# A change to a kernel

A Trainium2 kernel in Tile for eight cores. Each change is traced through the code before it is run; then its result is given, and at the end why.

## The reference

~~~python
import math
import jax, jax.numpy as jnp
from jax import lax
import numpy as np
D_MODEL = 1024
BATCH = 1
SEQ = 1024
DEPTH = 1
CHUNK = 64
Q_BLOCK = 128
EPS = 1e-6
D_MIX = D_MODEL
CONV_W = D_MIX // 4
CONV_K = 3
DIFF_HEADS = 4
DIFF_DH = D_MIX // 16
DIFF_DV = 2 * DIFF_DH
DIFF_W = DIFF_HEADS * DIFF_DV
GLA_HEADS = 4
GLA_DK = D_MIX // 16
GLA_DV = D_MIX // 16
GLA_W = GLA_HEADS * GLA_DV
GLA_RANK = 16
GLA_TAU = 16.0
D_FF = 4 * D_MODEL
SIZES = (CONV_W, CONV_W, CONV_W,
         DIFF_HEADS * 2 * DIFF_DH, DIFF_HEADS * 2 * DIFF_DH, DIFF_W,
         GLA_HEADS * GLA_DK, GLA_HEADS * GLA_DK, GLA_W, GLA_W, GLA_RANK)
D_IN = sum(SIZES)
SPLITS = tuple(int(s) for s in np.cumsum(SIZES)[:-1])
kernel_name = 'hybrid_conv_diffattn_gla_block'
def rms_norm(x, g):
    xf = x.astype(jnp.float32)
    y = xf * lax.rsqrt(jnp.mean(jnp.square(xf), axis=-1, keepdims=True) + EPS)
    return (y * g.astype(jnp.float32)).astype(x.dtype)
def short_conv(u, b_gate, c_gate, w):
    z = c_gate * u
    y = lax.conv_general_dilated(z, w.astype(z.dtype)[:, None, :], window_strides=(1,),
                                 padding=[(CONV_K - 1, 0)],
                                 dimension_numbers=('NWC', 'WIO', 'NWC'),
                                 feature_group_count=CONV_W)
    return b_gate * y
def diff_attention(q, k, v, q_g, k_g, lam, sub_g, lam_init):
    bsz, seq = q.shape[0], q.shape[1]
    q = rms_norm(q, q_g).astype(jnp.float32) * (DIFF_DH ** -0.5)
    k = rms_norm(k, k_g).astype(jnp.float32)
    v = v.astype(jnp.float32)
    nb = seq // Q_BLOCK
    qb = jnp.moveaxis(q.reshape(bsz, nb, Q_BLOCK, DIFF_HEADS, 2, DIFF_DH), 1, 0)
    pos = jnp.arange(seq)
    key_chunk = pos // CHUNK
    slopes = jnp.asarray([2.0 ** (-8.0 * (h + 1) / DIFF_HEADS) for h in range(DIFF_HEADS)],
                         dtype=jnp.float32)
    def block(args):
        q_blk, i = args
        tq = i * Q_BLOCK + jnp.arange(Q_BLOCK)
        dist = jnp.abs(tq[:, None] - pos[None, :]).astype(jnp.float32)
        visible = key_chunk[None, :] <= (tq // CHUNK)[:, None]
        bias = jnp.where(visible[None], -slopes[:, None, None] * dist[None], -jnp.inf)
        s = jnp.einsum('bqhcd,bkhcd->bchqk', q_blk, k) + bias
        p = jax.nn.softmax(s, axis=-1)
        a = p[:, 0] - lam * p[:, 1]
        return jnp.einsum('bhqk,bkhe->bqhe', a, v)
    o = lax.map(block, (qb, jnp.arange(nb)))
    o = jnp.moveaxis(o, 0, 1).reshape(bsz, seq, DIFF_HEADS, DIFF_DV)
    return rms_norm(o, sub_g) * (1.0 - lam_init)
def gla(q, k, v, g_out, a_lr, a_w, a_b, norm_g):
    bsz, seq = q.shape[0], q.shape[1]
    nc = seq // CHUNK
    shp_k = (bsz, nc, CHUNK, GLA_HEADS, GLA_DK)
    log_a = jax.nn.log_sigmoid((a_lr @ a_w + a_b).astype(jnp.float32)) / GLA_TAU
    b = jnp.cumsum(log_a.reshape(shp_k), axis=2)
    b_last = b[:, :, -1]
    qf = q.astype(jnp.float32).reshape(shp_k) * (GLA_DK ** -0.5)
    kf = k.astype(jnp.float32).reshape(shp_k)
    vf = v.astype(jnp.float32).reshape(bsz, nc, CHUNK, GLA_HEADS, GLA_DV)
    q_in = qf * jnp.exp(b)
    k_in = kf * jnp.exp(-b)
    k_end = kf * jnp.exp(b_last[:, :, None] - b)
    causal = jnp.tril(jnp.ones((CHUNK, CHUNK), dtype=bool))
    att = jnp.where(causal, jnp.einsum('bcthd,bcshd->bchts', q_in, k_in), 0.0)
    o_intra = jnp.einsum('bchts,bcshe->bcthe', att, vf)
    kv = jnp.einsum('bcshd,bcshe->bchde', k_end, vf)
    def step(state, inp):
        dec, kv_c = inp
        return dec[..., None] * state + kv_c, state
    s0 = jnp.zeros((bsz, GLA_HEADS, GLA_DK, GLA_DV), jnp.float32)
    _, s_prev = lax.scan(step, s0, (jnp.moveaxis(jnp.exp(b_last), 1, 0), jnp.moveaxis(kv, 1, 0)))
    o_inter = jnp.einsum('bcthd,bchde->bcthe', q_in, jnp.moveaxis(s_prev, 0, 1))
    o = (o_intra + o_inter).reshape(bsz, seq, GLA_HEADS, GLA_DV)
    o = rms_norm(o, norm_g).reshape(bsz, seq, GLA_W)
    return o * jax.nn.silu(g_out.astype(jnp.float32))
def setup_float32(seed: int = 0) -> dict:
    key = jax.random.key(0)
    ks = jax.random.split(key, 15)
    def nrm(k, shape, scale):
        return jax.random.normal(k, shape, jnp.float32) * scale
    return {
        'x': nrm(ks[0], (BATCH, SEQ, D_MODEL), 1.0),
        'ln1_g': 1.0 + nrm(ks[1], (DEPTH, D_MODEL), 0.02),
        'w_in': nrm(ks[2], (DEPTH, D_MODEL, D_IN), D_MODEL ** -0.5),
        'conv_w': nrm(ks[3], (DEPTH, CONV_K, CONV_W), CONV_K ** -0.5),
        'q_norm_g': 1.0 + nrm(ks[4], (DEPTH, DIFF_DH), 0.02),
        'k_norm_g': 1.0 + nrm(ks[5], (DEPTH, DIFF_DH), 0.02),
        'diff_lambda': nrm(ks[6], (DEPTH, 4, DIFF_DH), 0.1),
        'diff_subln_g': 1.0 + nrm(ks[7], (DEPTH, DIFF_DV), 0.02),
        'gla_alpha_w': nrm(ks[8], (DEPTH, GLA_RANK, GLA_HEADS * GLA_DK), GLA_RANK ** -0.5),
        'gla_alpha_b': nrm(ks[9], (DEPTH, GLA_HEADS * GLA_DK), 0.01),
        'gla_norm_g': 1.0 + nrm(ks[10], (DEPTH, GLA_DV), 0.02),
        'w_out': nrm(ks[11], (DEPTH, D_MIX, D_MODEL), D_MIX ** -0.5),
        'ln2_g': 1.0 + nrm(ks[12], (DEPTH, D_MODEL), 0.02),
        'w_mlp1': nrm(ks[13], (DEPTH, D_MODEL, D_FF), D_MODEL ** -0.5),
        'w_mlp2': nrm(ks[14], (DEPTH, D_FF, D_MODEL), D_FF ** -0.5),
    }
def reference_float32(x, ln1_g, w_in, conv_w, q_norm_g, k_norm_g, diff_lambda, diff_subln_g,
              gla_alpha_w, gla_alpha_b, gla_norm_g, w_out, ln2_g, w_mlp1, w_mlp2):
    bsz, seq = x.shape[0], x.shape[1]
    for l in range(DEPTH):
        h = rms_norm(x, ln1_g[l])
        z = h @ w_in[l]
        (u, c_b, c_c, d_q, d_k, d_v, g_q, g_k, g_v, g_g, g_a) = jnp.split(z, SPLITS, axis=-1)
        y_conv = short_conv(u, c_b, c_c, conv_w[l])
        lam_init = 0.8 - 0.6 * math.exp(-0.3 * l)
        lp = diff_lambda[l].astype(jnp.float32)
        lam = jnp.exp(jnp.sum(lp[0] * lp[1])) - jnp.exp(jnp.sum(lp[2] * lp[3])) + lam_init
        y_diff = diff_attention(d_q.reshape(bsz, seq, DIFF_HEADS, 2, DIFF_DH),
                                d_k.reshape(bsz, seq, DIFF_HEADS, 2, DIFF_DH),
                                d_v.reshape(bsz, seq, DIFF_HEADS, DIFF_DV),
                                q_norm_g[l], k_norm_g[l], lam, diff_subln_g[l], lam_init)
        y_gla = gla(g_q, g_k, g_v, g_g, g_a, gla_alpha_w[l], gla_alpha_b[l], gla_norm_g[l])
        y = jnp.concatenate([y_conv.astype(x.dtype),
                             y_diff.reshape(bsz, seq, DIFF_W).astype(x.dtype),
                             y_gla.astype(x.dtype)], axis=-1)
        x = x + y @ w_out[l]
        h2 = rms_norm(x, ln2_g[l])
        x = x + jnp.square(jax.nn.relu(h2 @ w_mlp1[l])) @ w_mlp2[l]
    return x
_drawn_inputs = setup_float32
def setup_float32(seed=0):
    import zlib
    import numpy as np
    out = dict(_drawn_inputs(seed))
    spreads = {}
    factors = {'q_norm_g': 7.083,
     'k_norm_g': 6.072,
     'diff_subln_g': 5.63,
     'gla_alpha_b': 8.0,
     'gla_norm_g': 8.0,
     'ln2_g': 3.605}
    for name, (base, spread) in spreads.items():
        noise = np.random.default_rng([zlib.crc32(name.encode()), seed]).standard_normal(out[name].shape)
        drawn = base * np.exp(spread * noise) if base else spread * noise
        out[name] = __import__('jax').numpy.asarray(drawn.astype(out[name].dtype))
    for name, factor in factors.items():
        out[name] = (out[name] * factor).astype(out[name].dtype)
    return out
def setup_inputs():
    return {k: jnp.asarray(v).astype(jnp.bfloat16) for k, v in setup_float32(0).items()}
def reference(**inputs):
    out = reference_float32(**{k: v.astype(jnp.float32) for k, v in inputs.items()})
    return jax.tree.map(lambda v: v.astype(jnp.bfloat16), out)
~~~

## The kernel

This version passes the check below. Parts that the changes do not touch are left out, as marked.

~~~python
import ml_dtypes
import numpy as np
import concourse.bass as bass
from concourse import mybir
BF = mybir.dt.bfloat16
F32 = mybir.dt.float32
F32R = mybir.dt.float32r
ACTF = mybir.ActivationFunctionType
ALU = mybir.AluOpType
# ... lines 10 to 15 stand in the diff
        "gla_alpha_w": (None, None, ("core_a", "core_b")),
        "gla_alpha_b": (None, ("core_a", "core_b")),
    }
# ... lines 19 to 28 stand in the diff
        slope = 2.0 ** (-2.0 * (c // 2 + 1))
        q, k = p[:, None], p[None, :]
        d = np.where(k > q, -2.0 * slope * (k - q), 0.0)
        d = np.where((k // 64) > (q // 64), -30000.0, d)
# ... lines 33 to 36 left out
def kernel(tc, ins, outs):
# ... lines 38 to 43 left out
    w_in = ins["w_in"][0].rearrange("(k p) f -> p k f", p=128)
    w_out = ins["w_out"][0].rearrange("(k p) f -> p k f", p=128)
    w1d = ins["w_mlp1"][0].rearrange("(k p) f -> p k f", p=128)
    w2d = ins["w_mlp2"][0].rearrange("(k p) f -> p k f", p=128)
    xr = x.rearrange("(t p) d -> p t d", p=128)
# ... lines 49 to 52 left out
    with sb_cm as sb, ov_cm as ov, psa_cm as psa, pss_cm as pss:
        def bank(shape, dt=F32):
            return psa.tile(shape, dt, tag="a", name="pa")
        def bank2(shape=(128, 1024), dt=F32):
            return pss.tile(list(shape), dt, tag="s", name="ps")
        wo = sb.tile([128, 8, 1024], BF, name="wo")
        w1 = sb.tile([128, 8, 4096], BF, name="w1")
# ... lines 60 to 107 stand in the diff
            xown = sb.tile([128, 1024], BF, name="xown")
            nc.sync.dma_start(out=lamb[:], in_=ins["diff_lambda"][0].rearrange("(o a) b -> o a b", o=1).to_broadcast([128, 4, 64]))
            nc.sync.dma_start(out=gd[:, 0:1], in_=ins["diff_subln_g"][0].rearrange("(p o) -> p o", o=1))
            nc.sync.dma_start(out=gd[0:64, 1:2], in_=ins["gla_norm_g"][0].rearrange("(p o) -> p o", o=1))
# ... lines 112 to 121 left out
            nc.vector.memset(onesb[:], 1.0)
            epst = sb.tile([128, 1], F32, name="epst")
# ... lines 124 to 135 stand in the diff
            vv = pa.tile([128, 8], F32, name="vv")
            lnv = pa.tile([128, 8], F32, name="lnv")
# ... lines 138 to 145 stand in the diff
            SA = sb.tile([128, 8, 96], BF, name="SA")
# ... lines 147 to 157 stand in the diff
            kin = pa.tile([64, 1024], BF, name="kin")
            kt = pa.tile([128, 8, 64], BF, name="kt")
            att = pa.tile([128, 8, 128], BF, name="att")
            sc0 = pa.tile([64, 32, 16], F32, name="sc0")
# ... lines 162 to 164 left out
            def gb(n, k0=0, k1=8):
                return g1[:, k0:k1].unsqueeze(2).to_broadcast([128, k1 - k0, n])
            T = {}
            def tr(i):
# ... lines 169 to 172 left out
                dst = xT[:, :, i * 128:(i + 1) * 128]
# ... lines 174 to 177 left out
            def stat(i):
                junk = wk.tile([128, 1024], BF, tag="junk", name="junk")
                nc.scalar.activation(out=junk[:], in_=X[i // 2][:, i % 2, :], func=ACTF.Square, accum_out=ss[:, i:i + 1])
            def rstd(n):
                s4 = slice(4 * n, 4 * n + 4)
                nc.vector.tensor_scalar(out=vv[:, s4], in0=ss[:, s4], scalar1=1.0 / 1024, scalar2=EPS, op0=ALU.mult, op1=ALU.add)
                nc.scalar.activation(out=lnv[:, s4], in_=vv[:, s4], func=ACTF.Ln)
# ... lines 185 to 191 stand in the diff
            def qk_mm(n):
                ps = bank([128, 512])
                T["qk", n] = ps
# ... lines 195 to 210 left out
            def qk_out(n):
                ps, rs = T["qk", n], T["rs"]
                nc.vector.scalar_tensor_tensor(out=kaug[0:64, half(n)], in0=ps[64:128, :], scalar=gqk[64:128, 0:1],
                                               in1=rs[64:128, :], op0=ALU.mult, op1=ALU.mult)
                nc.vector.tensor_tensor(out=qaug[0:64, half(n)], in0=ps[0:64, :], in1=rs[0:64, :], op=ALU.mult)
            def rbc(n):
# ... lines 217 to 249 stand in the diff
                pos = 0
                while pos < i * 128:
                    w = min(512, i * 128 - pos)
                    nc.tensor.matmul(S[:, pos:pos + w], lhsT=qs, rhs=kaug[:, pos:pos + w], start=True, stop=True)
# ... lines 254 to 259 left out
            def maxrow(n):
                mr = bank([1, 512])
                for a in range(4):
# ... lines 263 to 269 stand in the diff
                q1 = (n + 1) * 512
                S = bank2()
# ... lines 272 to 289 left out
            def pv(i):
                n = i // 4
                O = bank([128, 129])
                for j in range(i + 1):
                    P, off, qlo = PT[(n, j)]
                    a = off + i * 128 - qlo
                    nc.tensor.matmul(O[:], lhsT=P[:, a:a + 128], rhs=V[:, j, 1:130], start=(j == 0), stop=(j == i))
                rl = wk.tile([128, 1], F32, tag="rl", bufs=2, name="rl")
                nc.vector.reciprocal(out=rl[:], in_=O[:, 0:1])
                nc.vector.tensor_scalar(out=SD[:, i, :], in0=O[:, 1:129], scalar1=rl[:, 0:1], scalar2=None, op0=ALU.mult)
# ... lines 300 to 306 stand in the diff
                nc.scalar.activation(out=e1[:], in_=alf, func=ACTF.Abs)
                nc.vector.tensor_scalar(out=mn[:], in0=alf, scalar1=0.0, scalar2=None, op0=ALU.min)
                nc.scalar.activation(out=e1[:], in_=e1[:], func=ACTF.Exp, scale=-1.0)
                nc.scalar.activation(out=e1[:], in_=e1[:], func=ACTF.Ln, bias=1.0)
                T["e1"], T["mn"] = e1, mn
            def alpha_out():
                nc.vector.tensor_tensor(out=la[:].rearrange("p a b -> p (a b)"), in0=T["mn"][:], in1=T["e1"][:], op=ALU.subtract)
            def cums():
                bT = bank2()
# ... lines 316 to 323 stand in the diff
                    nc.tensor.transpose(kt_p[:, i, :], kin[:, i * 128:(i + 1) * 128], common[0:64, 0:64])
                nc.vector.tensor_copy(out=kt[:], in_=kt_p[:])
            def gatt():
                ap_ = bank2()
                for i in range(8):
                    nc.tensor.matmul(ap_[:, i * 128:(i + 1) * 128], lhsT=kin[:, i * 128:(i + 1) * 128],
                                     rhs=qin[:, i * 128:(i + 1) * 128], start=True, stop=True)
# ... lines 331 to 343 left out
            def gout():
                og = bank([128, 8, 32])
                for i in range(8):
                    nc.tensor.matmul(og[:, i, :], lhsT=att[:, i, :], rhs=V[:, i, 130:162], start=True, stop=False)
                    for c in range(2):
                        nc.tensor.matmul(og[64 * c:64 * c + 64, i, :], lhsT=qin[:, i * 128 + 64 * c:i * 128 + 64 * c + 64],
                                         rhs=Sb[:, 2 * i + c, :], start=False, stop=True)
# ... lines 351 to 359 stand in the diff
                ge = wk.tile([128, 8, 32], F32, tag="ge", name="ge")
                nc.gpsimd.tensor_scalar(out=gc[:], in0=V[:, :, 162:194], scalar1=-80.0, scalar2=None, op0=ALU.max)
                nc.scalar.activation(out=ge[:], in_=gc[:], func=ACTF.Exp, scale=-1.0)
# ... lines 363 to 377 stand in the diff
                nc.vector.memset(epst[:], EPS)
# ... lines 379 to 392 stand in the diff
                tr(1)
                nc.vector.tensor_tensor(out=wt[:], in0=wqk[:], in1=gb(128), op=ALU.mult)
                nc.vector.tensor_copy(out=wqh[:], in_=wt[:])
                tr(2)
                nc.vector.tensor_tensor(out=wql[:], in0=wt[:], in1=wqh[:], op=ALU.subtract)
# ... lines 398 to 489 stand in the diff
            nc.vector.tensor_reduce(out=lsum[:], in_=lpr[:], axis=AX.X, op=ALU.add)
            lex = pb.tile([128, 2], F32, name="lex")
            nc.scalar.activation(out=lex[:], in_=lsum[:], func=ACTF.Exp)
            nlam = pb.tile([128, 1], F32, name="nlam")
            nc.vector.scalar_tensor_tensor(out=nlam[:], in0=lex[:, 1:2], scalar=-0.2, in1=lex[:, 0:1], op0=ALU.add, op1=ALU.subtract)
            gdf = pb.tile([128, 2], F32, name="gdf")
            nc.vector.tensor_scalar(out=gdf[:, 0:1], in0=gd[:, 0:1], scalar1=0.8, scalar2=None, op0=ALU.mult)
            nc.vector.tensor_copy(out=gdf[:, 1:2], in_=gd[:, 1:2])
            yT = pb.tile([128, 8, 128], BF, name="yT")
# ... lines 499 to 541 stand in the diff
                    nc.tensor.matmul(wp[:, ns], lhsT=yT[:, k, :], rhs=wo[:, k, ns], start=False, stop=(k == 5))
                nc.vector.tensor_tensor(out=x1b[:, ns], in0=wp[:, ns], in1=xown[:, ns], op=ALU.add)
            hT = pb.tile([128, 8, 128], BF, name="hT")
# ... lines 545 to 552 left out
            ss2 = pb.tile([128, 1], F32, name="ss2")
            junk2 = wk.tile([128, 1024], BF, tag="junk", name="junk")
            nc.scalar.activation(out=junk2[:], in_=x1[:], func=ACTF.Square, accum_out=ss2[:])
# ... lines 556 to 562 stand in the diff
                    ff = f * 8 + j
                    for k in range(8):
                        nc.tensor.matmul(mp[:, j * 128:(j + 1) * 128], lhsT=w1[:, k, ff * 128:(ff + 1) * 128],
                                         rhs=hT[:, k, :], start=(k == 0), stop=(k == 7))
# ... lines 567 to 582 stand in the diff
~~~

## The check

Each version is built for the chip and then run in the instruction-level simulator with its race detector on. The run must end, and the outputs must be finite and agree with the reference within bounds. A version can fail by a data race, a semaphore race, a deadlock, NaN or inf, wrong values, a read of memory that it has not written, or a refusal by the build. The simulator fills memory that was never written with NaN and refuses most reads of bytes that still belong to an earlier tile. Tile gives a tile its slot at its first write; tiles of one tag take their slots in the order in which the code first writes them, while other ready work may be reordered; a deadlock over slots is found when the kernel is built.

## Change 1, to the kernel above

~~~diff
--- before.py
+++ after.py
@@ -10,6 +10,7 @@
 AX = mybir.AxisListType
 GROUP = [list(range(8))]
 EPS = 1e-6
+PIECES = ((0, 256), (256, 256), (512, 384), (896, 128))
 def input_shard_spec():
     return {
         "conv_w": (None, None, ("core_a", "core_b", "hbm")),
@@ -19,10 +20,11 @@
 def _tables():
     p = np.arange(128)
     same = (p[:, None] // 64) == (p[None, :] // 64)
-    ident = np.eye(128)
+    ext = np.zeros((128, 258))
+    ext[p, p + 2] = 1.0
     tri = (same & (p[:, None] <= p[None, :])).astype(np.float64)
     blk = same.astype(np.float64) / 64.0
-    common = np.concatenate([ident, tri, blk], axis=1).astype(np.float32)
+    common = np.concatenate([ext, tri, blk], axis=1).astype(np.float32)
     dmat = np.zeros((8, 128, 256), np.float32)
     krow = np.zeros((8, 1024), np.float32)
     for c in range(8):
@@ -60,48 +62,49 @@
         pa_cm = tc.sbuf_pool(name="pa", bufs=1)
         wk_cm = tc.sbuf_pool(name="wk", bufs=1)
         with pa_cm as pa, wk_cm as wk:
-            nc.scalar.add_instruction(mybir.InstLoadActFuncSet(name=nc.get_next_instruction_name(), ins=[], outs=[], act_func_set_id=6))
-            common = sb.tile([128, 384], BF, name="common")
+            X = [ov.tile([128, 2, 1024], BF, name=f"X{c}", offset=4096 * c) for c in range(4)]
+            for a in range(2):
+                nc.sync.dma_start(out=X[0][:, a, :], in_=xr[:, a, :])
+            common = sb.tile([128, 514], BF, name="common")
             nc.scalar.dma_start(out=common[:], in_=common_d[:, :])
-            ident, tri, blk = common[:, 0:128], common[:, 128:256], common[:, 256:384]
-            X = [ov.tile([128, 2, 1024], BF, name=f"X{c}", offset=4096 * c) for c in range(4)]
-            for c in range(4):
-                (nc.sync if c % 2 else nc.scalar).dma_start(out=X[c][:], in_=xr[:, 2 * c:2 * c + 2, :])
-            g1 = pa.tile([128, 8], BF, name="g1")
-            nc.scalar.dma_start(out=g1[:], in_=ins["ln1_g"][0].rearrange("(k p) -> p k", p=128))
+            ident, tri, blk = common[:, 2:130], common[:, 258:386], common[:, 386:514]
             pid_sp = nc.sync.partition_id()
             hoff = (pid_sp // 2)
             wqk = ov.tile([128, 8, 128], BF, name="wqk", offset=32768)
             wg = ov.tile([128, 8, 128], BF, name="wg", offset=34816)
-            wuc = ov.tile([128, 8, 80], BF, name="wuc", offset=40448)
-            wn = ov.tile([128, 8, 224], BF, name="wn", offset=36864)
+            wn = ov.tile([128, 8, 304], BF, name="wn", offset=36864)
             dm = pa.tile([128, 256], BF, name="dm")
             nc.sync.dma_start(out=wqk[:, :, 0:64], in_=w_in[:, :, bass.ds(768 + pid_sp * 64, 64)])
             nc.sync.dma_start(out=wqk[:, :, 64:128], in_=w_in[:, :, bass.ds(1280 + pid_sp * 64, 64)])
-            nc.sync.dma_start(out=wuc[:, :, 64:80], in_=w_in[:, :, 3328:3344])
-            nc.sync.dma_start(out=wuc[:, :, 0:32], in_=w_in[:, :, bass.ds(pid_sp * 32, 32)])
-            nc.sync.dma_start(out=wuc[:, :, 32:64], in_=w_in[:, :, bass.ds(512 + pid_sp * 32, 32)])
+            g1 = pa.tile([128, 8], BF, name="g1")
+            nc.scalar.dma_start(out=g1[:], in_=ins["ln1_g"][0].rearrange("(k p) -> p k", p=128))
+            for c in range(1, 4):
+                nc.scalar.dma_start(out=X[c][:], in_=xr[:, 2 * c:2 * c + 2, :])
+            nc.scalar.add_instruction(mybir.InstLoadActFuncSet(name=nc.get_next_instruction_name(), ins=[], outs=[], act_func_set_id=6))
+            nc.sync.dma_start(out=wn[:, :, 0:128], in_=w_in[:, :, bass.ds(1792 + hoff * 128, 128)])
+            nc.sync.dma_start(out=wn[:, :, 128:160], in_=w_in[:, :, bass.ds(2816 + pid_sp * 32, 32)])
+            nc.sync.dma_start(out=wn[:, :, 160:192], in_=w_in[:, :, bass.ds(3072 + pid_sp * 32, 32)])
+            nc.sync.dma_start(out=wn[:, :, 192:224], in_=w_in[:, :, bass.ds(256 + pid_sp * 32, 32)])
+            nc.sync.dma_start(out=wn[:, :, 224:256], in_=w_in[:, :, bass.ds(pid_sp * 32, 32)])
+            nc.sync.dma_start(out=wn[:, :, 256:288], in_=w_in[:, :, bass.ds(512 + pid_sp * 32, 32)])
+            nc.sync.dma_start(out=wn[:, :, 288:304], in_=w_in[:, :, 3328:3344])
             qaug = pa.tile([128, 1024], F32R, name="qaug")
             kaug = pa.tile([128, 1024], F32R, name="kaug")
             nc.vector.memset(kaug[64:128, :].bitcast(F32), 0.0)
             nc.vector.memset(kaug[96:97, :].bitcast(F32), 1.0)
+            nc.sync.dma_start(out=wg[:, :, 0:64], in_=w_in[:, :, bass.ds(2304 + hoff * 64, 64)])
+            nc.sync.dma_start(out=wg[:, :, 64:128], in_=w_in[:, :, bass.ds(2560 + hoff * 64, 64)])
             nc.sync.dma_start(out=dm[:], in_=dmat_d[bass.ds(pid_sp, 1), :, :].rearrange("o p f -> (o p) f"))
             nc.sync.dma_start(out=kaug[64:65, :].bitcast(F32), in_=krow_d[bass.ds(pid_sp, 1), :])
-            nc.sync.dma_start(out=wg[:, :, 0:64], in_=w_in[:, :, bass.ds(2304 + hoff * 64, 64)])
-            nc.sync.dma_start(out=wg[:, :, 64:128], in_=w_in[:, :, bass.ds(2560 + hoff * 64, 64)])
-            nc.sync.dma_start(out=wn[:, :, 0:128], in_=w_in[:, :, bass.ds(1792 + hoff * 128, 128)])
-            nc.sync.dma_start(out=wn[:, :, 128:160], in_=w_in[:, :, bass.ds(2816 + pid_sp * 32, 32)])
-            nc.sync.dma_start(out=wn[:, :, 160:192], in_=w_in[:, :, bass.ds(3072 + pid_sp * 32, 32)])
-            nc.sync.dma_start(out=wn[:, :, 192:224], in_=w_in[:, :, bass.ds(256 + pid_sp * 32, 32)])
             qg = pa.tile([128, 2], BF, name="qg")
             nc.gpsimd.dma_start(out=qg[64:128, 0:1], in_=ins["q_norm_g"][0].rearrange("(p o) -> p o", o=1))
             nc.gpsimd.dma_start(out=qg[64:128, 1:2], in_=ins["k_norm_g"][0].rearrange("(p o) -> p o", o=1))
-            aw = pa.tile([128, 64], BF, name="aw")
-            nc.gpsimd.memset(aw[64:96, :], 0.0)
-            nc.gpsimd.dma_start(out=aw[64:80, :], in_=ins["gla_alpha_w"][0])
-            nc.gpsimd.dma_start(out=aw[80:81, :], in_=ins["gla_alpha_b"][0:1, :])
-            cw = pa.tile([32, 3], BF, name="cw")
-            nc.gpsimd.dma_start(out=cw[:], in_=ins["conv_w"][0].rearrange("k c -> c k"))
+            aw = pa.tile([32, 64], BF, name="aw")
+            nc.gpsimd.memset(aw[:], 0.0)
+            nc.gpsimd.dma_start(out=aw[0:16, :], in_=ins["gla_alpha_w"][0])
+            nc.gpsimd.dma_start(out=aw[16:17, :], in_=ins["gla_alpha_b"][0:1, :])
+            cwb = pa.tile([128, 3, 32], BF, name="cwb")
+            nc.gpsimd.dma_start(out=cwb[:], in_=ins["conv_w"][0:1, :, :].to_broadcast([128, 3, 32]))
             lamb = sb.tile([128, 4, 64], BF, name="lamb")
             gd = sb.tile([128, 3], BF, name="gd")
             g2 = sb.tile([128, 8], BF, name="g2")
@@ -124,12 +127,12 @@
             epsb = pa.tile([128, 128], BF, name="epsb")
             gqk = pa.tile([128, 1], F32, name="gqk")
             sgn = pa.tile([128, 1], F32, name="sgn")
+            g1f = pa.tile([128, 8], F32, name="g1f")
             wt = pa.tile([128, 8, 128], F32, tag="wt", name="wt")
             wqh = pa.tile([128, 8, 128], BF, name="wqh")
             wql = pa.tile([128, 8, 128], BF, name="wql")
             wgs = pa.tile([128, 8, 128], BF, name="wgs")
-            wus = pa.tile([128, 8, 80], BF, name="wus")
-            wns = pa.tile([128, 8, 224], BF, name="wns")
+            wns = pa.tile([128, 8, 304], BF, name="wns")
             xT = ov.tile([128, 8, 1024], BF, name="xT", offset=16384)
             ss = pa.tile([128, 8], F32, name="ss")
             rr = pa.tile([128, 8], F32, name="rr")
@@ -138,8 +141,7 @@
             diagr = pa.tile([128, 8, 128], BF, name="diagr")
             diagv = pa.tile([128, 8, 128], BF, name="diagv")
             R = pa.tile([128, 1024], BF, name="R")
-            R2 = pa.tile([32, 1024], F32, name="R2")
-            V = pa.tile([128, 8, 226], BF, name="V")
+            V = pa.tile([128, 8, 306], BF, name="V")
             negm = pa.tile([128, 8], F32, name="negm")
             nmh = pa.tile([128, 8], BF, name="nmh")
             nml = pa.tile([128, 8], BF, name="nml")
@@ -147,11 +149,11 @@
             SD = sb.tile([128, 8, 128], BF, name="SD")
             RA = sb.tile([128, 8, 96], BF, name="RA")
             RD = sb.tile([128, 8, 128], BF, name="RD")
-            U = pa.tile([64, 512], F32, name="U")
-            Z = pa.tile([32, 1026], BF, name="Z")
-            aT = pa.tile([128, 1024], BF, name="aT")
-            wd = pa.tile([32, 3, 32], BF, name="wd")
-            cwf = pa.tile([32, 3], F32, name="cwf")
+            z = pa.tile([128, 8, 32], BF, name="z")
+            zk = pa.tile([128, 8, 3, 32], BF, name="zk")
+            EBR = pa.tile([128, 1024], BF, name="EBR")
+            ebias = pa.tile([128, 1], F32, name="ebias")
+            aT = pa.tile([32, 1024], BF, name="aT")
             la = pa.tile([128, 8, 64], BF, name="la")
             EB = pa.tile([128, 1024], F32, tag="wt", name="EB")
             qin = pa.tile([64, 1024], BF, name="qin")
@@ -185,7 +187,7 @@
                 nc.scalar.activation(out=rr[:, s4], in_=lnv[:, s4], func=ACTF.Exp, scale=-0.5)
                 nc.vector.tensor_tensor(out=diagv[:, s4, :], in0=ident.unsqueeze(1).to_broadcast([128, 4, 128]),
                                         in1=vv[:, s4].unsqueeze(2).to_broadcast([128, 4, 128]), op=ALU.mult)
-                nc.vector.tensor_tensor(out=diagr[:, s4, :], in0=ident.unsqueeze(1).to_broadcast([128, 4, 128]),
+                nc.gpsimd.tensor_tensor(out=diagr[:, s4, :], in0=ident.unsqueeze(1).to_broadcast([128, 4, 128]),
                                         in1=rr[:, s4].unsqueeze(2).to_broadcast([128, 4, 128]), op=ALU.mult)
             def half(n):
                 return slice(n * 512, n * 512 + 512)
@@ -217,33 +219,27 @@
                 rp = bank([128, 512])
                 nc.tensor.matmul(rp[:], lhsT=onesb[:, 0:128], rhs=diagr[:, 4 * n:4 * n + 4, :], start=True, stop=True)
                 nc.scalar.copy(out=R[:, half(n)], in_=rp[:])
-                nc.scalar.activation(out=R2[:, half(n)], in_=rp[0:32, :], func=ACTF.Square)
-            def uc_mm(n):
-                up = bank([128, 512])
-                for k in range(8):
-                    nc.tensor.matmul(up[0:80, :], lhsT=wus[:, k, :], rhs=xT[:, k, half(n)], start=(k == 0), stop=(k == 7))
-                T["up", n] = up
-            def uc_out(n):
-                up = T["up", n]
-                nc.vector.tensor_tensor(out=aT[64:80, half(n)], in0=up[64:80, :], in1=R[64:80, half(n)], op=ALU.mult)
-                nc.vector.tensor_tensor(out=U[32:64, :], in0=up[0:32, :], in1=R2[:, half(n)], op=ALU.mult)
-                nc.vector.tensor_tensor(out=Z[:, 2 + n * 512:514 + n * 512], in0=up[32:64, :], in1=U[32:64, :], op=ALU.mult)
             def g_mm(n):
                 gp = bank([128, 512])
                 for k in range(8):
                     nc.tensor.matmul(gp[:], lhsT=wgs[:, k, :], rhs=xT[:, k, half(n)], start=(k == 0), stop=(k == 7))
-                zg = wk.tile([128, 512], F32, tag="zg", bufs=2, name="zg")
-                nc.vector.tensor_tensor(out=zg[:], in0=gp[:], in1=R[:, half(n)], op=ALU.mult)
-                T["zg", n] = zg
-            def g_out(n):
-                zg = T["zg", n]
-                nc.vector.scalar_tensor_tensor(out=qin[:, half(n)], in0=zg[0:64, :], scalar=0.125, in1=EB[0:64, half(n)], op0=ALU.mult, op1=ALU.mult)
-                nc.vector.tensor_tensor(out=kin[:, half(n)], in0=zg[64:128, :], in1=EB[64:128, half(n)], op=ALU.mult)
+                nc.vector.tensor_tensor(out=kin[:, half(n)], in0=gp[64:128, :], in1=EBR[64:128, half(n)], op=ALU.mult)
+                nc.vector.tensor_tensor(out=qin[:, half(n)], in0=gp[0:64, :], in1=EBR[0:64, half(n)], op=ALU.mult)
             def v_mm(i):
-                vp = bank([128, 224])
+                vp = bank([128, 304])
                 for k in range(8):
                     nc.tensor.matmul(vp[:], lhsT=xT[:, k, i * 128:(i + 1) * 128], rhs=wns[:, k, :], start=(k == 0), stop=(k == 7))
-                nc.scalar.activation(out=V[:, i, 2:226], in_=vp[:], func=ACTF.Copy, scale=rr[:, i:i + 1])
+                nc.scalar.activation(out=V[:, i, 2:306], in_=vp[:], func=ACTF.Copy, scale=rr[:, i:i + 1])
+            def conv_z(n):
+                s4 = slice(4 * n, 4 * n + 4)
+                nc.gpsimd.tensor_tensor(out=z[:, s4, :], in0=V[:, s4, 226:258], in1=V[:, s4, 258:290], op=ALU.mult)
+                nc.gpsimd.tensor_tensor(out=zk[:, s4, :, :], in0=z[:, s4, :].unsqueeze(2).to_broadcast([128, 4, 3, 32]),
+                                        in1=cwb[:].unsqueeze(1).to_broadcast([128, 4, 3, 32]), op=ALU.mult)
+            def a_tr():
+                ap2 = bank([16, 8, 128], BF)
+                for i in range(8):
+                    nc.tensor.transpose(ap2[:, i, :], V[:, i, 290:306], ident)
+                nc.vector.tensor_copy(out=aT[0:16, :], in_=ap2[:].rearrange("p a b -> p (a b)"))
             def p1(i):
                 S = bank2()
                 qs = qaug[:, i * 128:(i + 1) * 128]
@@ -263,7 +259,7 @@
                     i = 4 * n + a
                     nc.tensor.matmul(mr[:, a * 128:(a + 1) * 128], lhsT=nmh[:, i:i + 1], rhs=ident, start=True, stop=False)
                     nc.tensor.matmul(mr[:, a * 128:(a + 1) * 128], lhsT=nml[:, i:i + 1], rhs=ident, start=False, stop=True)
-                nc.vector.tensor_copy(out=qaug[96:97, half(n)], in_=mr[:])
+                nc.scalar.copy(out=qaug[96:97, half(n)], in_=mr[:])
             PT = {}
             POFF = {(1, 0): 32768, (1, 2): 34816, (1, 4): 36864, (0, 0): 38656, (0, 2): 40448, (1, 6): 41728}
             def p2(n, ja):
@@ -300,7 +296,7 @@
             def alpha():
                 al = bank([128, 8, 64])
                 for i in range(8):
-                    nc.tensor.matmul(al[:, i, :], lhsT=aT[64:96, i * 128:(i + 1) * 128], rhs=aw[64:96, :], start=True, stop=True)
+                    nc.tensor.matmul(al[:, i, :], lhsT=aT[:, i * 128:(i + 1) * 128], rhs=aw[:], start=True, stop=True)
                 e1 = wk.tile([128, 512], F32, tag="lnm", name="e1")
                 mn = wk.tile([128, 512], F32, tag="rs", name="mn")
                 alf = al[:].rearrange("p a b -> p (a b)")
@@ -316,8 +312,11 @@
                 for i in range(8):
                     for d in range(2):
                         nc.tensor.matmul(bT[64 * d:64 * d + 64, i * 128:(i + 1) * 128], lhsT=la[:, i, :], rhs=tri, start=True, stop=True)
-                nc.scalar.activation(out=EB[:], in_=bT[:], func=ACTF.Exp, scale=sgn[:, 0:1])
-                nc.gpsimd.tensor_copy(out=sc0[:, :, 1:16], in_=EB[0:64, 63:960:64].unsqueeze(1).to_broadcast([64, 32, 15]))
+                nc.scalar.activation(out=EB[:], in_=bT[:], func=ACTF.Exp, scale=sgn[:, 0:1], bias=ebias[:, 0:1])
+                for n in range(2):
+                    (nc.gpsimd if n else nc.vector).tensor_tensor(out=EBR[:, half(n)], in0=EB[:, half(n)], in1=R[:, half(n)], op=ALU.mult)
+                nc.gpsimd.tensor_scalar(out=sc0[:, :, 1:16], in0=EB[0:64, 63:960:64].unsqueeze(1).to_broadcast([64, 32, 15]),
+                                        scalar1=8.0, scalar2=None, op0=ALU.mult)
             def ktr():
                 kt_p = bank([128, 8, 64], BF)
                 for i in range(8):
@@ -351,9 +350,10 @@
                 nc.vector.tensor_copy(out=SA[:, :, 0:32], in_=og[:])
             def conv():
                 cp = bank([128, 8, 32])
-                for i in range(8):
-                    for k in range(3):
-                        nc.tensor.matmul(cp[:, i, :], lhsT=Z[:, i * 128 + k:i * 128 + k + 128], rhs=wd[:, k, :], start=(k == 0), stop=(k == 2))
+                for k in (2, 1, 0):
+                    nc.tensor.matmul(cp[:], lhsT=common[:, k:k + 128], rhs=zk[:, :, k, :], start=(k == 2), stop=False)
+                for k in (1, 0):
+                    nc.tensor.matmul(cp[:, 1:8, :], lhsT=common[:, k + 128:k + 256], rhs=zk[:, 0:7, k, :], start=False, stop=(k == 0))
                 nc.vector.tensor_tensor(out=SA[:, :, 64:96], in0=cp[:], in1=V[:, :, 194:226], op=ALU.mult)
             def silu():
                 gc = wk.tile([128, 8, 32], F32, tag="gc", name="gc")
@@ -363,15 +363,11 @@
                 nc.scalar.activation(out=ge[:], in_=ge[:], func=ACTF.Ln, bias=1.0)
                 nc.scalar.activation(out=ge[:], in_=ge[:], func=ACTF.Exp, scale=-1.0)
                 nc.gpsimd.tensor_tensor(out=SA[:, :, 32:64], in0=ge[:], in1=V[:, :, 162:194], op=ALU.mult)
-            def send(dst, src):
-                with tc.collective(replica_groups=GROUP, shared_outs=[dst[:]], sems=1) as cc:
-                    (recv,) = cc.sems
-                    inc = cc.remote_dma_broadcast_einops(dst[:], src[:], remote_sem=recv, rearrange="R p S f -> S p R f")
-                    cc.wait_inc(recv, inc, acquire=[dst[:]])
             ET = mybir.EngineType
-            with tc.manual_schedule(engines={ET.PE, ET.DVE, ET.Activation}):
+            MAN = {ET.PE, ET.DVE, ET.Activation}
+            with tc.manual_schedule(engines=MAN):
                 wb_ = bank([128, 512])
-                for _ in range(10):
+                for _ in range(7):
                     nc.tensor.matmul(wb_[:], lhsT=onesb[:, 0:128], rhs=onesb[:], start=True, stop=True)
                 nc.vector.memset(qaug[64:128, :].bitcast(F32), 0.0)
                 nc.vector.memset(qaug[64:65, :].bitcast(F32), 1.0)
@@ -379,14 +375,14 @@
                 nc.vector.memset(epsb[:], EPS)
                 nc.vector.memset(sgn[0:64, :], 1.0 / 16.0)
                 nc.vector.memset(sgn[64:128, :], -1.0 / 16.0)
+                nc.vector.memset(ebias[0:64, :], -2.0794415416798357)
+                nc.vector.memset(ebias[64:128, :], 0.0)
                 nc.gpsimd.memset(V[:, :, 1:2], 1.0)
-                nc.gpsimd.memset(Z[:, 0:2], 0.0)
-                nc.gpsimd.memset(aT[64:96, :], 1.0)
+                nc.gpsimd.memset(aT[:], 1.0)
                 nc.gpsimd.memset(sc0[:, :, 0:1], 0.0)
                 nc.gpsimd.memset(sc1[:, :, 0:1], 0.0)
-                nc.gpsimd.tensor_tensor(out=wus[:], in0=wuc[:], in1=gb(80), op=ALU.mult)
+                nc.gpsimd.tensor_tensor(out=wns[:, 0:4, :], in0=wn[:, 0:4, :], in1=gb(304, 0, 4), op=ALU.mult)
                 nc.gpsimd.tensor_tensor(out=wgs[:], in0=wg[:], in1=gb(128), op=ALU.mult)
-                nc.gpsimd.tensor_tensor(out=wns[:], in0=wn[:], in1=gb(224), op=ALU.mult)
                 tr(0)
                 stat(0)
                 stat(1)
@@ -398,92 +394,92 @@
                 tr(3)
                 stat(2)
                 stat(3)
-                nc.vector.scalar_tensor_tensor(out=gqk[64:128, :], in0=qg[64:128, 0:1], scalar=0.125,
-                                               in1=qg[64:128, 1:2], op0=ALU.mult, op1=ALU.mult)
-                nc.vector.tensor_copy(out=cwf[:], in_=cw[:])
-                for k in range(3):
-                    nc.gpsimd.tensor_scalar(out=wd[:, k, :], in0=common[0:32, 0:32], scalar1=cwf[:, k:k + 1], scalar2=None, op0=ALU.mult)
+                rstd(0)
                 tr(4)
                 tr(5)
                 qk_mm(0)
-                rstd(0)
+                stat(4)
+                stat(5)
+                nc.vector.tensor_copy(out=g1f[:], in_=g1[:])
+                for k in range(4, 8):
+                    nc.scalar.activation(out=wns[:, k, :], in_=wn[:, k, :], func=ACTF.Copy, scale=g1f[:, k:k + 1])
                 qk_sq(0)
                 tr(6)
                 tr(7)
-                stat(4)
-                stat(5)
-                uc_mm(0)
+                nc.vector.scalar_tensor_tensor(out=gqk[64:128, :], in0=qg[64:128, 0:1], scalar=0.125,
+                                               in1=qg[64:128, 1:2], op0=ALU.mult, op1=ALU.mult)
+                v_mm(0)
                 qk_ms(0)
-                rbc(0)
                 stat(6)
                 stat(7)
                 qk_out(0)
+                v_mm(1)
+                rstd(1)
+                v_mm(2)
+                v_mm(3)
+                conv_z(0)
                 qk_mm(1)
-                rstd(1)
                 qk_sq(1)
-                uc_out(0)
-                uc_mm(1)
                 p1(0)
                 p1(1)
+                v_mm(4)
                 qk_ms(1)
+                v_mm(5)
+                p1(2)
+                v_mm(6)
+                qk_out(1)
+                p1(3)
+                v_mm(7)
+                conv_z(1)
+                rbc(0)
                 rbc(1)
-                p1(2)
-                p1(3)
-                qk_out(1)
-                uc_out(1)
+                maxrow(0)
+                p1(4)
+                a_tr()
+                p2(0, 0)
+                alpha()
+                p2(0, 2)
+                alpha_out()
+                p1(5)
+                cums()
+                p1(6)
                 g_mm(0)
-                maxrow(0)
-                alpha()
+                p1(7)
                 g_mm(1)
-                alpha_out()
-                p2(0, 0)
-                p2(0, 2)
-                v_mm(0)
-                p1(4)
-                v_mm(1)
-                cums()
-                p1(5)
-                v_mm(2)
-                p1(6)
-                g_out(0)
-                v_mm(3)
-                p1(7)
-                g_out(1)
-                v_mm(4)
+                conv()
                 ktr()
-                v_mm(5)
                 maxrow(1)
                 gatt()
-                v_mm(6)
-                v_mm(7)
                 p2(1, 0)
                 gstate()
                 p2(1, 2)
-                conv()
+                pv(0)
+                pv(1)
+                silu()
                 p2(1, 4)
-                for i in range(2):
-                    pv(i)
-                p2(1, 6)
-                silu()
+                pv(2)
                 gout()
-                for i in range(2, 4):
-                    pv(i)
-            send(RA, SA)
-            with tc.manual_schedule(engines={ET.PE, ET.DVE, ET.Activation}):
-                for i in range(4, 8):
-                    pv(i)
-            send(RD, SD)
-        w2 = [ov.tile([128, 32, 256], BF, name=f"w2{q}", offset=16384 * q) for q in range(2)]
-        for q in range(2):
-            nc.sync.dma_start(out=w2[q][:], in_=w2d[:, :, q * 256:(q + 1) * 256])
+            with tc.collective(replica_groups=GROUP, shared_outs=[RA[:], RD[:]], sems=2) as cc:
+                ra_sem, rd_sem = cc.sems
+                inc_a = cc.remote_dma_broadcast_einops(RA[:], SA[:], remote_sem=ra_sem, rearrange="R p S f -> S p R f")
+                with tc.manual_schedule(engines=MAN):
+                    p2(1, 6)
+                    for i in range(3, 8):
+                        pv(i)
+                inc_d = cc.remote_dma_broadcast_einops(RD[:], SD[:], remote_sem=rd_sem, rearrange="R p S f -> S p R f")
+                cc.wait_inc(ra_sem, inc_a, acquire=[RA[:]])
+                cc.wait_inc(rd_sem, inc_d, acquire=[RD[:]])
         pb_cm = tc.sbuf_pool(name="pb", bufs=1, reuse_waits="tile")
         wb_cm = tc.sbuf_pool(name="wb", bufs=1, reuse_waits="tile")
         with pb_cm as pb, wb_cm as wk:
-            w2.append(pb.tile([128, 32, 384], BF, name="w22"))
-            w2.append(pb.tile([128, 32, 128], BF, name="w23"))
-            for q, (c0, cw_) in ((2, (512, 384)), (3, (896, 128))):
-                nc.vector.tensor_copy(out=w2[q][0:1, 0, 0:1], in_=RD[0:1, 0, 0:1])
-                nc.sync.dma_start(out=w2[q][:], in_=w2d[:, :, c0:c0 + cw_])
+            w2 = [ov.tile([128, 32, 256], BF, name=f"w2{q}", offset=16384 * q) for q in range(2)]
+            w2.append(pb.tile([128, 32, 512], BF, name="w22"))
+            nc.sync.dma_start(out=w2[0][:], in_=w2d[:, :, 0:256])
+            nc.vector.tensor_copy(out=w2[1][0:1, 0, 0:1], in_=RD[0:1, 0, 0:1])
+            nc.vector.tensor_copy(out=w2[2][0:1, 0:32:16, 0:1], in_=RD[0:1, 0:2, 0:1])
+            nc.sync.dma_start(out=w2[1][:], in_=w2d[:, :, 256:512])
+            for a in range(2):
+                nc.sync.dma_start(out=w2[2][:, 16 * a:16 * a + 16, :], in_=w2d[:, 16 * a:16 * a + 16, 512:1024])
             lpr = pb.tile([128, 2, 64], F32, name="lpr")
             nc.gpsimd.tensor_tensor(out=lpr[:], in0=lamb[:, 0:4:2, :], in1=lamb[:, 1:4:2, :], op=ALU.mult)
             lsum = pb.tile([128, 2], F32, name="lsum")
@@ -499,43 +495,46 @@
             Y = pb.tile([128, 1024], BF, name="Y")
             ms12 = pb.tile([128, 8], F32, name="ms12")
             rst = pb.tile([128, 8], F32, name="rst")
-            nc.gpsimd.tensor_copy(out=Y[:, 0:256].rearrange("p (s c) -> p s c", s=8), in_=RA[:, :, 64:96])
+            x1b = pb.tile([128, 1024], BF, name="x1b")
+            x1 = pb.tile([128, 1024], F32, name="x1")
+            wp = bank2()
             sqg = wk.tile([128, 8, 32], F32, tag="sqg", name="sqg")
-            nc.gpsimd.tensor_tensor(out=sqg[:], in0=RA[:, :, 0:32], in1=RA[:, :, 0:32], op=ALU.mult)
+            nc.vector.tensor_tensor(out=sqg[:], in0=RA[:, :, 0:32], in1=RA[:, :, 0:32], op=ALU.mult)
+            nc.scalar.copy(out=Y[:, 0:256].rearrange("p (s c) -> p s c", s=8), in_=RA[:, :, 64:96])
             nc.vector.tensor_reduce(out=ms12[:, 4:8], in_=sqg[:].rearrange("p (h c) e -> p h (c e)", c=2), axis=AX.X, op=ALU.add)
             nc.scalar.activation(out=rst[:, 4:8], in_=ms12[:, 4:8], func=ACTF.Ln, scale=1.0 / 64, bias=epst[:, 0:1])
             nc.scalar.activation(out=rst[:, 4:8], in_=rst[:, 4:8], func=ACTF.Exp, scale=-0.5)
             yg = wk.tile([128, 8, 32], F32, tag="yg", name="yg")
-            nc.gpsimd.tensor_tensor(out=yg[:], in0=RA[:, :, 0:32], in1=RA[:, :, 32:64], op=ALU.mult)
-            nc.gpsimd.tensor_tensor(out=Y[:, 768:1024].rearrange("p (h e) -> p h e", h=4),
+            nc.vector.tensor_tensor(out=yg[:], in0=RA[:, :, 0:32], in1=RA[:, :, 32:64], op=ALU.mult)
+            nc.vector.tensor_tensor(out=Y[:, 768:1024].rearrange("p (h e) -> p h e", h=4),
                                     in0=yg[:].rearrange("p (h c) e -> p h (c e)", c=2),
                                     in1=rst[:, 4:8].unsqueeze(2).to_broadcast([128, 4, 64]), op=ALU.mult)
-            D = wk.tile([128, 4, 128], F32, tag="D", name="D")
-            nc.vector.scalar_tensor_tensor(out=D[:], in0=RD[:, 1:8:2, :], scalar=nlam[:, 0:1], in1=RD[:, 0:8:2, :],
-                                           op0=ALU.mult, op1=ALU.add)
-            dsq = wk.tile([128, 128], F32, tag="dsq", name="dsq")
-            for h in range(4):
-                nc.scalar.activation(out=dsq[:], in_=D[:, h, :], func=ACTF.Square, accum_out=ms12[:, h:h + 1])
-            nc.scalar.activation(out=rst[:, 0:4], in_=ms12[:, 0:4], func=ACTF.Ln, scale=1.0 / 128, bias=epst[:, 0:1])
-            nc.scalar.activation(out=rst[:, 0:4], in_=rst[:, 0:4], func=ACTF.Exp, scale=-0.5)
-            nc.vector.tensor_tensor(out=Y[:, 256:768].rearrange("p (h e) -> p h e", h=4), in0=D[:],
-                                    in1=rst[:, 0:4].unsqueeze(2).to_broadcast([128, 4, 128]), op=ALU.mult)
             yp = bank([128, 4, 128], BF)
             for a, k in enumerate((0, 1, 6, 7)):
                 nc.tensor.transpose(yp[:, a, :], Y[:, k * 128:(k + 1) * 128], ident)
-            nc.vector.tensor_copy(out=yT[:, 0:2, :], in_=yp[:, 0:2, :])
+            nc.scalar.copy(out=yT[:, 0:2, :], in_=yp[:, 0:2, :])
             nc.vector.tensor_scalar(out=yT[:, 6:8, :], in0=yp[:, 2:4, :], scalar1=gdf[:, 1:2], scalar2=None, op0=ALU.mult)
-            yp2 = bank([128, 4, 128], BF)
-            for a in range(4):
-                nc.tensor.transpose(yp2[:, a, :], Y[:, (2 + a) * 128:(3 + a) * 128], ident)
-            nc.vector.tensor_scalar(out=yT[:, 2:6, :], in0=yp2[:], scalar1=gdf[:, 0:1], scalar2=None, op0=ALU.mult)
-            x1b = pb.tile([128, 1024], BF, name="x1b")
-            x1 = pb.tile([128, 1024], F32, name="x1")
-            wp = bank2()
             for n in range(2):
                 ns = slice(n * 512, n * 512 + 512)
                 for a, k in enumerate((0, 1, 6, 7)):
                     nc.tensor.matmul(wp[:, ns], lhsT=yT[:, k, :], rhs=wo[:, k, ns], start=(a == 0), stop=False)
+            D = wk.tile([128, 4, 128], F32, tag="D", name="D")
+            dsq = wk.tile([128, 128], F32, tag="dsq", name="dsq")
+            yps = []
+            for t in range(2):
+                h2 = slice(2 * t, 2 * t + 2)
+                nc.vector.scalar_tensor_tensor(out=D[:, h2, :], in0=RD[:, 4 * t + 1:4 * t + 4:2, :], scalar=nlam[:, 0:1],
+                                               in1=RD[:, 4 * t:4 * t + 4:2, :], op0=ALU.mult, op1=ALU.add)
+                for h in (2 * t, 2 * t + 1):
+                    nc.scalar.activation(out=dsq[:], in_=D[:, h, :], func=ACTF.Square, accum_out=ms12[:, h:h + 1])
+                nc.scalar.activation(out=rst[:, h2], in_=ms12[:, h2], func=ACTF.Ln, scale=1.0 / 128, bias=epst[:, 0:1])
+                nc.scalar.activation(out=rst[:, h2], in_=rst[:, h2], func=ACTF.Exp, scale=-0.5)
+                nc.vector.tensor_tensor(out=Y[:, 256 + 256 * t:512 + 256 * t].rearrange("p (h e) -> p h e", h=2), in0=D[:, h2, :],
+                                        in1=rst[:, h2].unsqueeze(2).to_broadcast([128, 2, 128]), op=ALU.mult)
+                yp2 = bank([128, 2, 128], BF)
+                for a in range(2):
+                    nc.tensor.transpose(yp2[:, a, :], Y[:, (2 + 2 * t + a) * 128:(3 + 2 * t + a) * 128], ident)
+                nc.vector.tensor_scalar(out=yT[:, 2 + 2 * t:4 + 2 * t, :], in0=yp2[:], scalar1=gdf[:, 0:1], scalar2=None, op0=ALU.mult)
             for n in range(2):
                 ns = slice(n * 512, n * 512 + 512)
                 for k in (2, 3, 4, 5):
@@ -556,7 +555,7 @@
             r2q = pb.tile([128, 1], F32, name="r2q")
             nc.vector.tensor_scalar(out=ss2[:], in0=ss2[:], scalar1=1.0 / 1024, scalar2=EPS, op0=ALU.mult, op1=ALU.add)
             nc.vector.reciprocal(out=r2q[:], in_=ss2[:])
-            aF = pb.tile([128, 32, 128], BF, name="aF")
+            aF = ov.tile([128, 32, 128], BF, name="aF", offset=32768)
             for f in range(4):
                 mp = bank2()
                 for j in range(8):
@@ -567,16 +566,16 @@
                 ar = wk.tile([128, 1024], BF, tag="ar", name="ar")
                 nc.scalar.activation(out=ar[:], in_=mp[:], func=ACTF.Relu)
                 nc.vector.tensor_tensor(out=aF[:, f * 8:f * 8 + 8, :].rearrange("p a b -> p (a b)"), in0=ar[:], in1=ar[:], op=ALU.mult)
-            for q, (c0, cw_) in enumerate(((0, 256), (256, 256), (512, 384), (896, 128))):
-                qs = slice(c0, c0 + cw_)
-                op_ = bank([128, cw_])
-                for ff in range(32):
-                    nc.tensor.matmul(op_[:], lhsT=aF[:, ff, :], rhs=w2[q][:, ff, :], start=(ff == 0), stop=(ff == 31))
-                mine = pb.tile([128, cw_], BF, tag="mine", bufs=2, name="mine")
-                nc.vector.scalar_tensor_tensor(out=mine[:], in0=op_[:], scalar=r2q[:, 0:1], in1=x1[:, qs], op0=ALU.mult, op1=ALU.add)
-                ev = pb.tile([128, 8, cw_], BF, tag="ev", bufs=2, name="ev")
-                with tc.collective(replica_groups=GROUP, shared_outs=[ev[:]], sems=1) as cc:
-                    (recv,) = cc.sems
-                    inc = cc.remote_dma_broadcast_einops(ev[:], mine[:], remote_sem=recv, repeat="R p f -> S p R f")
-                    cc.wait_inc(recv, inc, acquire=[ev[:]])
-                nc.sync.dma_start(out=outs[0][0].rearrange("(s p) d -> p s d", p=128)[:, :, qs], in_=ev[:])
+            ev = [pb.tile([128, 8, w], BF, name=f"ev{c0}") for c0, w in PIECES]
+            with tc.collective(replica_groups=GROUP, shared_outs=[e[:] for e in ev], sems=len(PIECES), stream="out") as cc:
+                for q, (c0, cw_) in enumerate(PIECES):
+                    qs = slice(c0, c0 + cw_)
+                    op_ = bank([128, cw_])
+                    wq, wc = (w2[q], 0) if q < 2 else (w2[2], c0 - 512)
+                    for ff in range(32):
+                        nc.tensor.matmul(op_[:], lhsT=aF[:, ff, :], rhs=wq[:, ff, wc:wc + cw_], start=(ff == 0), stop=(ff == 31))
+                    mine = pb.tile([128, cw_], BF, name=f"mine{q}")
+                    nc.vector.scalar_tensor_tensor(out=mine[:], in0=op_[:], scalar=r2q[:, 0:1], in1=x1[:, qs], op0=ALU.mult, op1=ALU.add)
+                    inc = cc.remote_dma_broadcast_einops(ev[q][:], mine[:], remote_sem=cc.sems[q], repeat="R p f -> S p R f")
+                    cc.wait_inc(cc.sems[q], inc, acquire=[ev[q][:]])
+                    nc.sync.dma_start(out=outs[0][0].rearrange("(s p) d -> p s d", p=128)[:, :, qs], in_=ev[q][:])
~~~

### Trace

1. Hunks in order.
- Tables: `PIECES`; `common` becomes 514 columns (258 `ext`, 128 `tri`, 128 `blk`), with `ext[p, p + 2] = 1.0`.
- Loads: `wuc` merges into `wn` [128,8,304]; `aw` moves to partitions 0..31; `cwb` replaces `cw`; DMA order changes.
- Tiles: `g1f`, `wns` 304, `V` 306, `z`, `zk`, `EBR`, `ebias`, `aT` [32,1024]; `R2`, `U`, `Z`, `wd` go.
- Functions: `diagr` to GpSimd; `uc_*` and `g_out` go; `conv_z` and `a_tr` are added; `v_mm` widens; `maxrow` copies on ScalarE; `alpha`, `cums` and `conv` change; `send` goes.
- Schedule: new order, and one collective with `ra_sem` and `rd_sem`.
- Tail: `w2` becomes three tiles, `aF` moves to `ov`, D is split in two halves, `ev` and `mine` become per piece, with four semaphores.

2. Columns of `common`. `ident = common[:, 2:130]` holds 1 at p+2-2 = p, so it is an identity. `tri` is 258:386 and `blk` is 386:514, which match the concatenation widths 258+128+128 = 514. The declaration of `common_d` is left out, so its shape is not printed.

3. Conv. `common[:, k:k + 128]` is 1 where m = p+2-k. For k=2, out[m] reads row m; for k=1, row m-1; for k=0, row m-2. This is the reference's left padding of two. The carry slice `common[:, k + 128:k + 256]` is 1 where p = m+126+k: k=1 gives m=0 from p=127; k=0 gives m=0,1 from p=126,127. The highest column is 256, inside `ext`. `cp[:, 1:8, :]` takes `zk[:, 0:7, ...]`, so tile 1 gets tile 0. Only the first matmul has `start`, and it covers all 256 columns of `cp`. The new conv is right.

4. Who else reads `common` by raw columns, since columns 0..127 are no longer an identity? The old `wd` line with `common[0:32, 0:32]` is removed. But `ktr` holds `nc.tensor.transpose(kt_p[:, i, :], kin[:, i * 128:(i + 1) * 128], common[0:64, 0:64])`. The hunk at 316 ends with `for i in range(8):` as context, and the next hunk starts at 351, so this line stays as printed.
In the new table `common[p, m]` for p,m in 0..63 is 1 only where m = p+2. Columns 0 and 1 are all zero; rows 62 and 63 are all zero.
The Trainium skill's TensorE page gives a PE transpose as `out = in.T @ identity`. For i=0: kt_p[s, m] = sum over p of kin[p, s]·common[p, m] = kin[m-2, s] for m ≥ 2, and 0 for m = 0,1. The same holds at i=3 and i=7. Feature 0 lands in column 2, and features 62 and 63 are lost.

5. What consumes it? `kt` is copied from `kt_p`, 64 columns per tile. The body of `gstate` is left out, but `gout` multiplies `qin` by `Sb[:, 2 * i + c, :]`, the state, and `kt` is the keys with tokens on partitions, the form that the sum over tokens of the kv state needs. `qin` is in the unshifted feature order, so q feature d meets state row d, which holds k feature d-2. The inter-chunk term is then wrong for every chunk after the first, before an RMS norm with a gain of about 8. The values stay finite, because zeros and displaced finite keys enter.

6. Merged projection. Columns of `V`: attention values 2:130, GLA values 130:162, gate 162:194, b gate 194:226, u 226:258, c gate 258:290, a 290:306. `conv_z` multiplies 226:258 by 258:290, both scaled by rr, as wanted. 304 fp32 columns are 1216 B, inside a bank. `a_tr` uses the shifted `ident`, correctly; its bank is 8·128·2 = 2048 B.
`aT` is memset to 1, then rows 0..15 are overwritten; row 16 meets the bias in `aw[16:17]`, and rows 17..31 meet zeros. `wns` k=0..3 comes from GpSimd and 4..7 from ScalarE with `g1f`, written just before. All eight are covered before `v_mm(0)`.

7. Scale. `ebias` is -ln 8 on partitions 0..63, so EB there is exp(b)/8 and gives `qin` its 0.125; `sc0` takes EB times 8, restoring the decay. `EBR` needs R: `rbc(0)` and `rbc(1)` precede `cums()`. Closed by those calls.

8. Order. `v_mm(0)` follows `rstd(0)`, and `v_mm(4)` follows `rstd(1)`. `conv()` follows `conv_z(1)`. `pv(2)` needs `p2(0, 2)`, already emitted. `p2(1, 6)` precedes `pv(6)`. New GpSimd operands (`diagr`, `z`, `zk`, half of `EBR`, `sc0`) are all in SBUF, so no PSUM rule is broken.

9. Slots and space. `wn` takes 8·304·2 = 4864 B, 36864..41728, just below the PT tile at 41728. `aF` takes 32768..40960 after PT is dead; `w2[1]` ends at 32768. `ev` totals 16384 B against 12288 before, while `aF` leaves `pb` with 8192 B, so the pool shrinks.

10. Collectives. `ra_sem` and `rd_sem` are separate and each has its own wait; the out pieces have one semaphore and one `ev` each. `SA` is complete before `inc_a`: `conv`, `silu` and `gout` all precede it. How the builder treats the manual schedule inside the collective cannot be read here, and no printed line shows a cycle.

11. Weighing. The one certain fault is step 4: the retained `common[0:64, 0:64]` is a two-column shift after the table changed. It occurs on every schedule, raises no access or sync error, and corrupts the GLA inter-chunk part. What could save it is only a transpose model that ignores its identity operand. The forecast is finite wrong values at the comparison.

Verdict before the run: it gives wrong values (chance of passing: 9 in 100).

### Result

The version gave wrong values.

~~~text
AssertionError: relative error 3.644020e-01 > 2e-2
assert 0.3644020016860964 < 0.02
~~~

## Trying a fix

Step 4 found it: `ktr` still passes `common[0:64, 0:64]`, now a two-column shift, which accounts for relative error 3.644020e-01 against the bound 2e-2. The transpose needs columns 2:66, the first 64 of `ident`. No other printed raw column use has the slip.

~~~diff
--- before.py
+++ after.py
@@ -321,5 +321,5 @@
                 kt_p = bank([128, 8, 64], BF)
                 for i in range(8):
-                    nc.tensor.transpose(kt_p[:, i, :], kin[:, i * 128:(i + 1) * 128], common[0:64, 0:64])
+                    nc.tensor.transpose(kt_p[:, i, :], kin[:, i * 128:(i + 1) * 128], common[0:64, 2:66])
                 nc.vector.tensor_copy(out=kt[:], in_=kt_p[:])
             def gatt():
~~~

For rows p in 0..63, columns 2:66 of `common` hold 1 at m = p, so each key feature returns to its own column of `kt`. The slice starts 4 bytes into the row and keeps its 64 by 64 shape, so no space or ordering changes. The remaining risk is the left-out body of `gstate`: a direct read of `EB`, now an eighth on partitions 0..63, would leave wrong values. The scaled `sc0` makes that unlikely. Chance of passing: 90 in 100.

The patched version passed the check.

The run confirms that the one line was enough: the values fall within the bounds, and the forecast's worry about the left-out body of `gstate`, a guess, brought no failure. The patched version was not run on a chip. The patch cures the fault. It gives up no part of the change and adds no order. Slicing `ident[0:64, 0:64]` would name the same elements.

## Why change 1 failed

The rule is that of the Trainium skill's TensorE page: a transpose is a product with the operand passed as identity, so a displaced diagonal displaces the result. In the failing run only the comparison of values reported it. A chip is harmed too: by that formula the same operand gives wrong keys there (not run). Before the change the slice was right because `common` began with `np.eye(128)`, so its raw columns and `ident` named the same elements.

The trace in hindsight. The forecast was right. Step 4 decided it, and its numbers recount correctly. Step 5 rested partly on the left-out body of `gstate`, and step 2 left the declaration of `common_d` open; the failing version reached a numeric comparison, so that shape did not stop the build. Step 10 left open how the builder takes a manual schedule inside the collective; the patched version keeps that code and passed the check.

To carry over. When the layout of a packed constant table changes, look for every read that slices it by raw columns instead of by its named view, in unchanged lines too, and recompute what each slice now holds.
